# A change to a kernel

A Trainium2 kernel in Tile. Each change is traced through the code before it is run; then its result is given, and at the end why.

## The inputs

From the reference program:

~~~python
D_MODEL = 1024
BATCH = 1
SEQ = 1024
DEPTH = 1
N_META = 16
BLOCK = 128
PAD_FRONT = BLOCK - N_META
NORM_EPS = 1e-6
NEG = -1e30
SSD_HEADDIM = 64
SSD_HEADS = 16
SSD_INNER = SSD_HEADS * SSD_HEADDIM
SSD_GROUPS = 2
SSD_STATE = 128
SSD_CONV = 4
SSD_CONV_DIM = SSD_INNER + 2 * SSD_GROUPS * SSD_STATE
ATT_HEADS = 8
ATT_HEAD_DIM = 64
ATT_QK = ATT_HEADS * 2 * ATT_HEAD_DIM
ATT_V = ATT_HEADS * 2 * ATT_HEAD_DIM
D_FF = ((8 * D_MODEL // 3 + 255) // 256) * 256
SPLIT_SIZES = [SSD_INNER,
               SSD_CONV_DIM,
               SSD_HEADS,
               ATT_QK, ATT_QK, ATT_V,
               2 * D_MODEL]
IN_COLS = sum(SPLIT_SIZES)
SPLIT_POINTS = list(np.cumsum(SPLIT_SIZES)[:-1])
kernel_name = "hybrid_ssd_diffattn_gated_block"
_drawn_inputs = setup_inputs
def setup_inputs(seed: int = 0) -> dict:
    key = jax.random.key(seed)
    ks = jax.random.split(key, 24)
    f32 = jnp.float32
    nrm = lambda k, shp, s: jax.random.normal(k, shp, f32) * s
    dt0 = jnp.exp(jax.random.uniform(ks[9], (DEPTH, SSD_HEADS), f32)
                  * (math.log(0.1) - math.log(0.001)) + math.log(0.001))
    return {
        "x": nrm(ks[0], (BATCH, SEQ, D_MODEL), 1.0),
        "meta_tokens": nrm(ks[1], (N_META, D_MODEL), 1.0),
        "norm_mix_g": 1.0 + nrm(ks[2], (DEPTH, D_MODEL), 0.02),
        "w_in": nrm(ks[3], (DEPTH, D_MODEL, IN_COLS), D_MODEL ** -0.5),
        "gate_bias": nrm(ks[4], (DEPTH, 2 * D_MODEL), 0.01),
        "conv_w": nrm(ks[5], (DEPTH, SSD_CONV_DIM, SSD_CONV), SSD_CONV ** -0.5),
        "conv_b": nrm(ks[6], (DEPTH, SSD_CONV_DIM), 0.01),
        "dt_bias": dt0 + jnp.log(-jnp.expm1(-dt0)),
        "a_log": jnp.log(jax.random.uniform(ks[7], (DEPTH, SSD_HEADS), f32, 1.0, 16.0)),
        "d_skip": 1.0 + nrm(ks[8], (DEPTH, SSD_HEADS), 0.1),
        "ssd_norm_g": 1.0 + nrm(ks[10], (DEPTH, SSD_INNER), 0.02),
        "lambda_q1": nrm(ks[11], (DEPTH, ATT_HEAD_DIM), 0.1),
        "lambda_k1": nrm(ks[12], (DEPTH, ATT_HEAD_DIM), 0.1),
        "lambda_q2": nrm(ks[13], (DEPTH, ATT_HEAD_DIM), 0.1),
        "lambda_k2": nrm(ks[14], (DEPTH, ATT_HEAD_DIM), 0.1),
        "subln_g": 1.0 + nrm(ks[15], (DEPTH, 2 * ATT_HEAD_DIM), 0.02),
        "w_ssd_branch": nrm(ks[16], (DEPTH, SSD_INNER, D_MODEL), SSD_INNER ** -0.5),
        "w_attn_branch": nrm(ks[17], (DEPTH, ATT_V, D_MODEL), ATT_V ** -0.5),
        "w_out": nrm(ks[18], (DEPTH, D_MODEL, D_MODEL), D_MODEL ** -0.5),
        "norm_ffn_g": 1.0 + nrm(ks[19], (DEPTH, D_MODEL), 0.02),
        "w_gate_ffn": nrm(ks[20], (DEPTH, D_MODEL, D_FF), D_MODEL ** -0.5),
        "w_up_ffn": nrm(ks[21], (DEPTH, D_MODEL, D_FF), D_MODEL ** -0.5),
        "w_down_ffn": nrm(ks[22], (DEPTH, D_FF, D_MODEL), D_FF ** -0.5),
        "norm_final_g": 1.0 + nrm(ks[23], (D_MODEL,), 0.02),
    }
def setup_inputs(seed=0):
    import zlib
    import numpy as np
    out = dict(_drawn_inputs(seed))
    spreads = {}
    factors = {'norm_mix_g': 2.734,
     'gate_bias': 8.0,
     'conv_b': 7.863,
     'ssd_norm_g': 59.685,
     'lambda_k2': 3.793,
     'subln_g': 71.462,
     'norm_ffn_g': 13.052,
     'norm_final_g': 24.397,
     'd_skip': 40.682}
    for name, (base, spread) in spreads.items():
        noise = np.random.default_rng([zlib.crc32(name.encode()), seed]).standard_normal(out[name].shape)
        drawn = base * np.exp(spread * noise) if base else spread * noise
        out[name] = __import__('jax').numpy.asarray(drawn.astype(out[name].dtype))
    for name, factor in factors.items():
        out[name] = (out[name] * factor).astype(out[name].dtype)
    return out
~~~

## The kernel

This version passes the check below. Parts that the changes do not touch are left out, as marked.

~~~python
import math
from contextlib import ExitStack
import concourse.bass as bass
import concourse.tile as tile
from concourse import mybir
from concourse.masks import make_identity
from concourse._compat import with_exitstack
F32 = mybir.dt.float32
F32R = mybir.dt.float32r
AF = mybir.ActivationFunctionType
ALU = mybir.AluOpType
AX = mybir.AxisListType
PSUM = bass.MemoryType.PSUM
DRAM = bass.MemoryType.DRAM
P = 128
D = 1024
SEQ = 1024
NM = 16
L = SEQ + NM
NK = D // P
NT = SEQ // P
NC = NT + 1
H = 16
HD = 64
AH = 8
FF = 2816
NF = FF // P
EPS = 1e-6
LAM_INIT = 0.8 - 0.6 * math.exp(-0.3 * 0)
C_Z, C_XBC, C_DT = 0, 1024, 2560
C_Q, C_K, C_V, C_G = 2576, 3600, 4624, 5648
NG1 = 11
SCB = 3
FILL_AT = (2, 4, 6)
ALL_CH = ((0, 346), (346, 346), (692, 348))
TOK_CH = ((NM, 512), (NM + 512, 512))
# ... lines 37 to 44 left out
):
# ... lines 46 to 48 left out
    cp = ctx.enter_context(tc.tile_pool(name="cp", bufs=1))
    st = ctx.enter_context(tc.tile_pool(name="st", bufs=1))
    pp = ctx.enter_context(tc.tile_pool(name="pp", bufs=1, space=PSUM))
    dp = ctx.enter_context(tc.tile_pool(name="dp", bufs=1, space=DRAM))
    seq = [0]
    def nm(s):
        seq[0] += 1
        return f"{s}_{seq[0]}"
    def psum(tag, bufs):
        return pp.tile([P, 512], F32, tag=tag, name=nm(tag), bufs=bufs)
    def ps_mm():
        return psum("mm", 2)
    def ps_sc():
        return psum("sc", SCB)
    def ps_tp():
        return psum("tp", 2)
    def ps_av():
        return psum("av", 4 - SCB)
    def dram(shape, name):
        return dp.tile(shape, F32, name=name, tag=name)
    def split_w(src, pool, nraw, nhi, nlo, shape):
        raw = (pool if nraw else st).tile(shape, F32, tag="raw", name=nm("raw"), bufs=nraw or 2)
        nc.sync.dma_start(raw, src)
        hi = pool.tile(shape, F32R, tag="whi", name=nm("whi"), bufs=nhi)
        nc.scalar.copy(hi, raw)
        lo = pool.tile(shape, F32R, tag="wlo", name=nm("wlo"), bufs=nlo)
        nc.gpsimd.tensor_tensor(out=lo, in0=raw, in1=hi.bitcast(F32), op=ALU.subtract)
        return hi, lo
    def load_w(w, c0):
        src = w[:, c0 : c0 + P].rearrange("(k p) c -> p k c", p=P)
        return split_w(src, st, 2, 2, 2, [P, NK, P])
    def load_kh(src, pool, eng=None):
        raw = st.tile([P, 4, 256], F32, tag="raw", name=nm("raw"), bufs=2)
        nc.sync.dma_start(raw, src.rearrange("(k p) c -> p k c", p=P))
        hi = pool.tile([P, 4, 256], F32R, tag="whi", name=nm("whi"), bufs=2)
        nc.scalar.copy(hi, raw)
        lo = pool.tile([P, 4, 256], F32R, tag="wlo", name=nm("wlo"), bufs=2)
        (eng or nc.gpsimd).tensor_tensor(
            out=lo, in0=raw, in1=hi.bitcast(F32), op=ALU.subtract
        )
        return hi, lo
    def mm3(ps, lh, ll, rh, rl, first, last):
        nc.tensor.matmul(ps, lh, rh, start=first, stop=False)
        nc.tensor.matmul(ps, ll, rh, start=False, stop=False)
        nc.tensor.matmul(ps, lh, rl, start=False, stop=last)
    ident = cp.tile([P, P], F32, name="ident")
    make_identity(nc, ident)
    ones2 = cp.tile([P, 2], F32, name="ones2")
    nc.vector.memset(ones2, 1.0)
    mhalf = cp.tile([P, 8], F32, name="mhalf")
    nc.vector.memset(mhalf, -0.5)
    def rsqrt_col(dst, src, mul, eps):
        n = dst.shape[1]
        nc.vector.tensor_scalar(
            out=dst, in0=src, scalar1=mul, scalar2=eps, op0=ALU.mult, op1=ALU.add
        )
        nc.gpsimd.tensor_tensor(out=dst, in0=dst, in1=mhalf[: dst.shape[0], :n], op=ALU.pow)
    z_d = dram([SEQ, D], "z_d")
    acs_d = dram([NT, H, P], "acs_d")
    y_d = dram([SEQ, D], "y_d")
    ya_d = dram([D, SEQ], "ya_d")
    gt_d = dram([2 * D, SEQ], "gt_d")
    ga_d = dram([D, SEQ], "ga_d")
    h_d = dram([SEQ, D], "h_d")
    rs_d = dram([AH, NT, P], "rs_d")
    u_pool = tc.tile_pool(name="u_pool", bufs=1, side="right")
    up = u_pool.__enter__()
    uTh = up.tile([P, NK, L], F32R, name="uTh")
    uTl = up.tile([P, NK, L], F32R, name="uTl")
    PR_FFN, PR_SSD, PR_GB, PR_CB, PR_SUB, NPR = 0, 8, 16, 32, 44, 45
    par = cp.tile([P, NPR], F32, name="par")
    w_in2 = w_in[0]
    def load_z(n, kh, pool, eng=None):
        src = w_in2[kh * 512 : (kh + 1) * 512, C_Z + n * 256 : C_Z + (n + 1) * 256]
        return load_kh(src, pool, eng)
    def z_quarter(n, ws):
        for tp in range(NT // 2):
            ps = ps_mm()
            for j in range(2):
                o = NM + (2 * tp + j) * P
                for k in range(NK):
                    wh, wl = ws[k // 4]
                    mm3(
                        ps[:, j * 256 : (j + 1) * 256], uTh[:, k, o : o + P],
                        uTl[:, k, o : o + P], wh[:, k % 4, :], wl[:, k % 4, :],
                        k == 0, k == NK - 1,
                    )
            t = st.tile([P, 512], F32, tag="gt", name=nm("zt"), bufs=2)
            nc.scalar.activation(t, ps, AF.Tanh, scale=0.5)
            nc.vector.scalar_tensor_tensor(
                out=t, in0=t, scalar=1.0, in1=ps, op0=ALU.add, op1=ALU.mult
            )
            nc.sync.dma_start(
# ... lines 142 to 146 left out
    with tc.tile_pool(name="prep", bufs=1) as pr:
        gmx = pr.tile([P, D], F32, name="gmx")
        prow = pr.tile([NPR, P], F32, name="prow")
        xm = pr.tile([NM, D], F32, name="xm")
        xts = []
        def load_x(tb):
            xt = pr.tile([P, D], F32, tag="xt", name=nm("xt"), bufs=8)
            nc.sync.dma_start(xt, x2[tb * P : (tb + 1) * P, :])
            xts.append(xt)
# ... lines 156 to 162 left out
        for src, r0, n in (
            (norm_ffn_g, PR_FFN, 8), (ssd_norm_g, PR_SSD, 8),
            (gate_bias, PR_GB, 16), (conv_b, PR_CB, 12), (subln_g, PR_SUB, 1),
        ):
            nc.sync.dma_start(prow[r0 : r0 + n, :], src[0].rearrange("(r c) -> r c", c=P))
        def u_rows(xt, rows, o):
            xn = pr.tile([P, D], F32, tag="xn", name=nm("xn"), bufs=2)
            ss = pr.tile([P, 2], F32, tag="ss", name=nm("ss"), bufs=4)
# ... lines 171 to 200 left out
        z_quarter(0, zw0)
    def proj_T(c0, chunks, evac, psf=ps_mm):
        wh, wl = load_w(w_in2, c0)
        for o, w in chunks:
            ps = psf()
            for k in range(NK):
                mm3(
                    ps[:, :w], wh[:, k, :], wl[:, k, :], uTh[:, k, o : o + w],
                    uTl[:, k, o : o + w], k == 0, k == NK - 1,
                )
            evac(ps, o, w)
    def gates_block(b):
        def evac(ps, o, w):
            gt = st.tile([P, 512], F32, tag="gt", name=nm("gt"), bufs=2)
            nc.scalar.activation(gt, ps, AF.Tanh, scale=0.5, bias=gbh[:, b : b + 1])
            nc.sync.dma_start(gt_d[b * P : (b + 1) * P, o - NM : o - NM + w], gt)
        proj_T(C_G + b * P, TOK_CH, evac)
    gbh = cp.tile([P, 16], F32, name="gbh")
# ... lines 219 to 221 left out
    g08 = cp.tile([P, 1], F32, name="g08")
# ... lines 223 to 226 left out
    with tc.tile_pool(name="ssd", bufs=1, reuse_waits="tile") as sp:
        def t4(name):
            return sp.tile([P, L + 3], F32, tag="t4", name=nm(name), bufs=5)
        def t2(name, tag="t2", bufs=4):
            return sp.tile([P, 512], F32, tag=tag, name=nm(name), bufs=bufs)
        tri = sp.tile([P, P], F32, name="tri")
# ... lines 233 to 243 left out
        cwh = sp.tile([P, 12, 4], F32, name="cwh")
        nc.sync.dma_start(cwh, conv_w[0].rearrange("(b p) k -> p b k", p=P))
        nc.vector.tensor_scalar(out=cwh, in0=cwh, scalar1=0.5, scalar2=None, op0=ALU.mult)
        cbh = sp.tile([P, 12], F32, name="cbh")
# ... lines 248 to 250 left out
        dtb = sp.tile([P, H], F32, name="dtb")
        nc.sync.dma_start(dtb, dt_bias[0].partition_broadcast(P))
        aex = sp.tile([P, H], F32, name="aex")
        nc.sync.dma_start(aex, a_log[0].partition_broadcast(P))
        nc.scalar.activation(aex, aex, AF.Exp)
        dsk = sp.tile([P, H], F32, name="dsk")
        nc.sync.dma_start(dsk, d_skip[0].partition_broadcast(P))
        wdr = sp.tile([P, NK, H], F32, name="wdr")
        nc.sync.dma_start(wdr, w_in2[:, C_DT : C_DT + H].rearrange("(k p) c -> p k c", p=P))
        zer = sp.tile([P, NK, H], F32, name="zer")
        nc.vector.memset(zer, 0.0)
        wd = sp.tile([P, NK, 4 * H], F32R, name="wd")
# ... lines 263 to 268 left out
        fold = sp.tile([4 * H, H], F32, name="fold")
# ... lines 270 to 272 left out
        def time_steps():
# ... lines 274 to 289 left out
            def small(name):
                return sp.tile([P, NC, H], F32, tag=name, name=name)
# ... lines 292 to 351 left out
        xs = sp.tile([P, NC, D], F32, name="xs")
        bT = sp.tile([P, 2, L], F32, name="bT")
        cT = sp.tile([P, 2, L], F32, name="cT")
        bk = sp.tile([P, NC, 256], F32, name="bk")
# ... lines 356 to 402 left out
        for c in range(NC):
            R = NM if c == 0 else P
# ... lines 405 to 411 left out
            for g in range(2):
# ... lines 413 to 426 left out
                snew = sp.tile([P, 512], F32, tag="state", name=nm("state"), bufs=4)
# ... lines 428 to 444 left out
            cbm = sp.tile([P, 2, P], F32, tag="cbm", name=nm("cbm"), bufs=2)
# ... lines 446 to 495 left out
    with tc.tile_pool(name="att", bufs=1, reuse_waits="tile") as ap:
        base = ap.tile([P, L], F32, name="base")
# ... lines 498 to 505 left out
        lq = ap.tile([P, 4, HD], F32, name="lq")
# ... lines 507 to 509 left out
        lam = ap.tile([P, 4], F32, name="lam")
# ... lines 511 to 519 left out
        vms = [ap.tile([P, P], F32R, name=f"vm{i}") for i in range(2)]
        ams = [ap.tile([P, 256], F32R, name=f"am{i}") for i in range(2)]
# ... lines 522 to 525 left out
        kls = [[ap.tile([P, L], F32R, name=f"kl{i}{c}") for c in range(2)] for i in range(2)]
# ... lines 527 to 537 left out
        for h in range(AH):
            slope = 2.0 ** (-(h + 1))
            qsc = HD ** -0.5 / slope
            q0 = ap.tile([P, SEQ], F32R, tag="q0", name=nm("q0"), bufs=2)
            q1 = ap.tile([P, SEQ], F32R, tag="q1", name=nm("q1"), bufs=2)
            k0 = ap.tile([P, L], F32R, tag="k0", name=nm("k0"), bufs=2)
            k1 = ap.tile([P, L], F32R, tag="k1", name=nm("k1"), bufs=2)
            kl = kls[h % 2]
            vT = ap.tile([P, L], F32, tag="vT", name=nm("vT"), bufs=1)
            vh = ap.tile([P, NT, P], F32R, tag="vh", name=nm("vh"), bufs=2)
            vl = ap.tile([P, NT, P], F32R, tag="vl", name=nm("vl"), bufs=2)
            def evac_q(ps, o, w):
                o -= NM
                for t, s, r in ((q0, 0, 64), (q1, 64, 0)):
                    hi = t[s : s + 64, o : o + w]
                    nc.scalar.activation(hi, ps[s : s + 64, :w], AF.Copy, scale=qsc)
                    nc.vector.scalar_tensor_tensor(
                        out=t[r : r + 64, o : o + w], in0=ps[s : s + 64, :w], scalar=qsc,
                        in1=hi.bitcast(F32), op0=ALU.mult, op1=ALU.subtract,
                    )
            def evac_k(ps, o, w):
                for t, s, low in ((k0, 0, kl[0]), (k1, 64, kl[1])):
                    hi = t[s : s + 64, o : o + w]
                    nc.scalar.copy(hi, ps[s : s + 64, :w])
                    nc.vector.tensor_tensor(
                        out=low[s : s + 64, o : o + w], in0=ps[s : s + 64, :w],
                        in1=hi.bitcast(F32), op=ALU.subtract,
                    )
# ... lines 566 to 595 left out
            c0 = ap.tile([P, NT], F32, tag="c0", name=nm("c0"), bufs=2)
            ms = ap.tile([P, NT], F32, tag="ms", name=nm("ms"), bufs=2)
            for pr2 in range(NT // 2):
                arows = []
                for i in (2 * pr2, 2 * pr2 + 1):
                    W = NM + (i + 1) * P
# ... lines 602 to 606 left out
                    mx = ap.tile([P, 8], F32, tag="mx", name=nm("mx"), bufs=4)
                    sm = ap.tile([P, 4], F32, tag="sm", name=nm("sm"), bufs=4)
                    sts = []
                    for comp, (qt, kt) in enumerate(((q0, k0), (q1, k1))):
                        S = ap.tile([P, L], F32, tag="S", name=nm("S"), bufs=6)
# ... lines 612 to 652 left out
                for gi, grp in enumerate(groups):
# ... lines 654 to 676 left out
                    ath = ap.tile([P, 512], F32R, tag="ath", name=nm("ath"), bufs=2)
                    atl = ap.tile([P, 512], F32R, tag="atl", name=nm("atl"), bufs=2)
# ... lines 679 to 689 left out
                oT = ap.tile([P, 256], F32, tag="oT", name=nm("oT"), bufs=2)
                nc.scalar.copy(oT, po[:, :256])
                nc.sync.dma_start(ya_d[h * P : (h + 1) * P, qs2], oT)
                sq = ap.tile([P, 256], F32, tag="sq", name=nm("sq"), bufs=1)
# ... lines 694 to 706 left out
            rsT = ap.tile([NT, P], F32, tag="rsT", name=nm("rsT"), bufs=1)
            nc.vector.tensor_copy(rsT, prs[:NT, :P])
            nc.sync.dma_start(rs_d[h], rsT)
    pool_a = tc.tile_pool(name="pool_a", bufs=1, reuse_waits="tile")
    ap2 = pool_a.__enter__()
    wk_pool = tc.tile_pool(name="wk", bufs=1, reuse_waits="tile")
    wk = wk_pool.__enter__()
    brp = tc.tile_pool(name="brp", bufs=1, reuse_waits="tile")
    mp = brp.__enter__()
    def t1k(name, tag):
        return mp.tile([P, SEQ], F32, tag=tag, name=nm(name), bufs=2)
    def load_ya(pool):
        th = pool.tile([P, NK, SEQ], F32R, tag="h", name=nm("sh"))
        tl = pool.tile([P, NK, SEQ], F32R, tag="l", name=nm("sl"))
        for k in range(NK):
            raw = t1k("braw", "y")
            nc.sync.dma_start(raw, ya_d[k * P : (k + 1) * P, :])
            rb = t1k("rb", "zz")
            nc.sync.dma_start(rb, rs_d[k].rearrange("b q -> (b q)").partition_broadcast(P))
            nc.vector.scalar_tensor_tensor(
                out=raw, in0=raw, scalar=g08, in1=rb, op0=ALU.mult, op1=ALU.mult
            )
            nc.scalar.copy(th[:, k, :], raw)
            nc.vector.tensor_tensor(
                out=tl[:, k, :], in0=raw, in1=th[:, k, :].bitcast(F32), op=ALU.subtract
            )
        return th, tl
    for f in fill:
        f()
    YA = load_ya(ap2)
    u_pool.__exit__(None, None, None)
    pool_b = tc.tile_pool(name="pool_b", bufs=1, side="right", reuse_waits="tile")
    bp = pool_b.__enter__()
    yzh = bp.tile([P, NK, SEQ], F32R, tag="h", name="yzh")
    yzl = bp.tile([P, NK, SEQ], F32R, tag="l", name="yzl")
    def norm_yz(tb):
        ts = slice(tb * P, (tb + 1) * P)
        y = t1k("y", "y")
        nc.sync.dma_start(y, y_d[ts, :])
        zz = t1k("zz", "zz")
        nc.sync.dma_start(zz, z_d[ts, :])
        ss = mp.tile([P, 2], F32, tag="ss", name=nm("ss"), bufs=2)
        nc.vector.tensor_tensor(out=y, in0=y, in1=zz, op=ALU.mult)
        nc.scalar.activation(zz, y, AF.Square, accum_out=ss[:, 0:1])
        rsqrt_col(ss[:, 1:2], ss[:, 0:1], 1.0 / D, 4.0 * EPS)
        nc.vector.tensor_scalar(
            out=y, in0=y, scalar1=ss[:, 1:2], scalar2=None, op0=ALU.mult
        )
        for q in range(2):
            pt = ps_tp()
            for j in range(4):
                b = 4 * q + j
                nc.tensor.transpose(pt[:, j * P : (j + 1) * P], y[:, b * P : (b + 1) * P], ident)
            gq = par[:, PR_SSD + 4 * q : PR_SSD + 4 * q + 4]
            z3 = zz[:, q * 512 : (q + 1) * 512].rearrange("p (j t) -> p j t", t=P)
            nc.vector.tensor_tensor(
                out=z3, in0=pt.rearrange("p (j t) -> p j t", t=P),
                in1=gq.unsqueeze(2).to_broadcast([P, 4, P]), op=ALU.mult,
            )
            hi = yzh[:, 4 * q : 4 * q + 4, ts]
            nc.scalar.copy(hi, z3)
            nc.vector.tensor_tensor(
                out=yzl[:, 4 * q : 4 * q + 4, ts], in0=z3, in1=hi.bitcast(F32), op=ALU.subtract
            )
    def branch(w, dbk, th, tl, evac):
        wh, wl = load_w(w, dbk * P)
        for t in range(2):
            ts = slice(t * 512, t * 512 + 512)
            ps = ps_mm()
            for k in range(NK):
                mm3(
                    ps, wh[:, k, :], wl[:, k, :], th[:, k, ts], tl[:, k, ts], k == 0,
                    k == NK - 1,
                )
            evac(ps, ts)
    yah, yal = YA
    for b in range(8):
        tg = t1k("tg", "tg")
        nc.sync.dma_start(tg, gt_d[D + b * P : D + (b + 1) * P, :])
        def evac(ps, ts):
            nc.vector.scalar_tensor_tensor(
                out=tg[:, ts], in0=tg[:, ts], scalar=1.0, in1=ps, op0=ALU.add, op1=ALU.mult
            )
        branch(w_attn_branch[0], b, yah, yal, evac)
        nc.sync.dma_start(ga_d[b * P : (b + 1) * P, :], tg)
        if b < 4:
            norm_yz(2 * b)
            norm_yz(2 * b + 1)
    mh = ap2.tile([P, NK, SEQ], F32R, tag="h", name="mh")
    ml = ap2.tile([P, NK, SEQ], F32R, tag="l", name="ml")
    for b in range(8):
# ... lines 798 to 800 left out
        nc.sync.dma_start(ga, ga_d[b * P : (b + 1) * P, :])
        def evac(ps, ts):
            nc.vector.scalar_tensor_tensor(
                out=tg[:, ts], in0=tg[:, ts], scalar=1.0, in1=ps, op0=ALU.add, op1=ALU.mult
            )
            nc.vector.tensor_tensor(out=tg[:, ts], in0=tg[:, ts], in1=ga[:, ts], op=ALU.add)
            nc.scalar.copy(mh[:, b, ts], tg[:, ts])
            nc.vector.tensor_tensor(
                out=ml[:, b, ts], in0=tg[:, ts], in1=mh[:, b, ts].bitcast(F32), op=ALU.subtract
            )
        branch(w_ssd_branch[0], b, yzh, yzl, evac)
    brp.__exit__(None, None, None)
    u2h, u2l = [], []
    with tc.tile_pool(name="wop", bufs=1, reuse_waits="tile") as wp:
        for t in range(2):
            hts = []
            for j in range(4):
                tok = (4 * t + j) * P
                ht = wp.tile([P, D], F32, tag="ht", name=nm("ht"), bufs=6)
                nc.sync.dma_start(ht, x2[tok : tok + P, :])
                hts.append(ht)
            for n in range(4):
                ws = []
                for kh in range(2):
                    src = w_out[0][kh * 512 : (kh + 1) * 512, n * 256 : (n + 1) * 256]
                    ws.append(load_kh(src, (st, wk)[kh]))
                for jp in range(2):
                    ps = (ps_mm, ps_sc)[jp]()
                    for j in range(2):
                        o = (4 * t + 2 * jp + j) * P
                        for k in range(NK):
                            wh, wl = ws[k // 4]
                            mm3(
                                ps[:, j * 256 : (j + 1) * 256], mh[:, k, o : o + P],
                                ml[:, k, o : o + P], wh[:, k % 4, :], wl[:, k % 4, :], k == 0,
                                k == NK - 1,
                            )
                    for j in range(2):
                        hc = hts[2 * jp + j][:, n * 256 : (n + 1) * 256]
                        nc.vector.scalar_tensor_tensor(
                            out=hc, in0=ps[:, j * 256 : (j + 1) * 256], scalar=0.5, in1=hc,
                            op0=ALU.mult, op1=ALU.add,
                        )
            u2 = bp.tile([P, 2, NK, 512], F32R, tag="h" if t == 0 else "l", name=nm("u2"))
            uh, ul = u2[:, 0], u2[:, 1]
            u2h.append(uh)
            u2l.append(ul)
            for j in range(4):
                tok = (4 * t + j) * P
                ht = hts[j]
                nc.sync.dma_start(h_d[tok : tok + P, :], ht)
                xn = wp.tile([P, D], F32, tag="xn", name=nm("xn"), bufs=1)
                ss = wp.tile([P, 2], F32, tag="ss", name=nm("ss"), bufs=4)
                nc.scalar.activation(xn, ht, AF.Square, accum_out=ss[:, 0:1])
                rsqrt_col(ss[:, 1:2], ss[:, 0:1], 1.0 / D, EPS)
                nc.vector.tensor_scalar(
                    out=ht, in0=ht, scalar1=ss[:, 1:2], scalar2=None, op0=ALU.mult
                )
            for k in range(NK):
                pt = ps_tp()
                for j in range(4):
                    nc.tensor.transpose(
                        pt[:, j * P : (j + 1) * P], hts[j][:, k * P : (k + 1) * P], ident
                    )
                g = par[:, PR_FFN + k : PR_FFN + k + 1]
                nc.scalar.activation(uh[:, k, :], pt, AF.Copy, scale=g)
                nc.vector.scalar_tensor_tensor(
                    out=ul[:, k, :], in0=pt, scalar=g, in1=uh[:, k, :].bitcast(F32),
                    op0=ALU.mult, op1=ALU.subtract,
                )
    wk_pool.__exit__(None, None, None)
    pool_a.__exit__(None, None, None)
    with tc.tile_pool(name="ffn", bufs=1, reuse_waits="tile") as fp:
        hid = []
        for f in range(NF):
            gh, gl = ahead if f == 1 else load_w(w_gate_ffn[0], f * P)
            uh, ul = load_w(w_up_ffn[0], f * P)
            if f == 0:
                src = w_gate_ffn[0][:, P : 2 * P].rearrange("(k p) c -> p k c", p=P)
                ahead = split_w(src, fp, 0, 1, 1, [P, NK, P])
            hd = fp.tile([P, SEQ], F32, tag=f"hid{f}", name=nm("hid"))
            hid.append(hd)
            for t in range(2):
                pg = ps_mm()
                for k in range(NK):
                    mm3(pg, gh[:, k, :], gl[:, k, :], u2h[t][:, k, :], u2l[t][:, k, :], k == 0,
                        k == NK - 1)
                pu = ps_sc()
                for k in range(NK):
                    mm3(pu, uh[:, k, :], ul[:, k, :], u2h[t][:, k, :], u2l[t][:, k, :], k == 0,
                        k == NK - 1)
                hs = hd[:, t * 512 : (t + 1) * 512]
                nc.scalar.activation(hs, pg, AF.Silu)
                nc.vector.tensor_tensor(out=hs, in0=hs, in1=pu, op=ALU.mult)
        pool_b.__exit__(None, None, None)
        with tc.tile_pool(name="dn", bufs=1, side="right", reuse_waits="tile") as dn:
            gf = fp.tile([P, D], F32, name="gf")
            nc.sync.dma_start(gf, norm_final_g.partition_broadcast(P))
            for t in range(2):
                accs = [ps_mm(), ps_mm(), ps_sc(), ps_sc(), ps_sc(), ps_tp(), ps_tp(), ps_av()]
                for f0 in range(0, NF, 2):
                    ops = []
                    for f in (f0, f0 + 1):
                        src = w_down_ffn[0][f * P : (f + 1) * P, :].rearrange(
                            "p (a c) -> p a c", c=P
                        )
                        if t == 1 and f0 == NF - 2:
                            wh, wl = split_w(src, dn, 0, 2, 2, [P, NK, P])
                        else:
                            wh, wl = split_w(src, st, 2, 2, 2, [P, NK, P])
                        wh = wh.rearrange("p a c -> p (a c)")
                        wl = wl.rearrange("p a c -> p (a c)")
                        ah = fp.tile([P, 512], F32R, tag="ah", name=nm("ah"), bufs=3)
                        al = fp.tile([P, 512], F32R, tag="al", name=nm("al"), bufs=3)
                        hs = hid[f][:, t * 512 : (t + 1) * 512]
                        nc.scalar.copy(ah, hs)
                        nc.vector.tensor_tensor(
                            out=al, in0=hs, in1=ah.bitcast(F32), op=ALU.subtract
                        )
                        ops.append((f, wh, wl, ah, al))
                    order = [(o, j) for o in ops for j in range(4)]
                    if f0 == NF - 2:
                        order = [(o, j) for j in range(4) for o in ops]
                    for (f, wh, wl, ah, al), j in order:
                        for n in range(2):
                            mm3(
                                accs[2 * j + n], ah[:, j * P : (j + 1) * P],
                                al[:, j * P : (j + 1) * P], wh[:, n * 512 : (n + 1) * 512],
                                wl[:, n * 512 : (n + 1) * 512], f == 0, f == NF - 1,
                            )
                hrs = []
                for j in range(4):
                    tok = (4 * t + j) * P
                    ht = dn.tile([P, D], F32, tag="hr", name=nm("hr"), bufs=5)
                    nc.sync.dma_start(ht, h_d[tok : tok + P, :])
                    hrs.append(ht)
                def fin_add(j):
                    ht = hrs[j]
                    for n in range(2):
                        hc = ht[:, n * 512 : (n + 1) * 512]
                        nc.vector.tensor_tensor(out=hc, in0=hc, in1=accs[2 * j + n], op=ALU.add)
                    jk = dn.tile([P, D], F32, tag="jk", name=nm("jk"), bufs=4)
                    ss = dn.tile([P, 4], F32, tag="ss", name=nm("ss"), bufs=4)
                    for n in range(2):
                        cs = slice(n * 512, (n + 1) * 512)
                        nc.scalar.activation(
                            jk[:, cs], ht[:, cs], AF.Square, scale=D ** -0.5,
                            accum_out=ss[:, n : n + 1],
                        )
                    nc.vector.scalar_tensor_tensor(
# ... lines 951 to 953 left out
                    nc.gpsimd.tensor_tensor(
                        out=ss[:, 3:4], in0=ss[:, 2:3], in1=mhalf[:, 0:1], op=ALU.pow
                    )
                    for n in range(2 * t):
                        cs = slice(n * 512, (n + 1) * 512)
                        (nc.vector, nc.gpsimd)[n if j < 3 else 0].tensor_tensor(
                            out=ht[:, cs], in0=ht[:, cs], in1=gf[:, cs], op=ALU.mult
                        )
                    return ht, jk, ss
                def fin_out(j, ht, jk, ss):
                    tok = (4 * t + j) * P
                    for n in range(2):
                        cs = slice(n * 512, (n + 1) * 512)
                        if t == 0:
                            nc.vector.scalar_tensor_tensor(
                                out=jk[:, cs], in0=ht[:, cs], scalar=ss[:, 3:4], in1=gf[:, cs],
                                op0=ALU.mult, op1=ALU.mult,
                            )
                        elif n == 0:
                            nc.vector.tensor_scalar(
                                out=jk[:, cs], in0=ht[:, cs], scalar1=ss[:, 3:4], scalar2=None,
                                op0=ALU.mult,
                            )
                        else:
                            nc.scalar.activation(
                                jk[:, cs], ht[:, cs], AF.Copy, scale=ss[:, 3:4]
                            )
                        nc.sync.dma_start(out2[tok : tok + P, cs], jk[:, cs])
                held = fin_add(0)
                for j in range(1, 4):
                    nxt = fin_add(j)
                    fin_out(j - 1, *held)
                    held = nxt
                fin_out(3, *held)
TC_KW = {"schedule_with_timeline_sim": True}
_INS = [
    "x", "meta_tokens", "norm_mix_g", "w_in", "gate_bias", "conv_w", "conv_b", "dt_bias",
    "a_log", "d_skip", "ssd_norm_g", "lambda_q1", "lambda_k1", "lambda_q2", "lambda_k2",
    "subln_g", "w_ssd_branch", "w_attn_branch", "w_out", "norm_ffn_g", "w_gate_ffn",
    "w_up_ffn", "w_down_ffn", "norm_final_g",
]
_OUTS = [((1, 1024, 1024), "float32")]
def kernel(**inputs):
    import numpy as _np
    import concourse.bacc as _bacc
    import concourse.tile as _tile
    from concourse import mybir as _mybir
    from concourse.bass_utils import run_bass_kernel_spmd as _run
    nc = _bacc.Bacc("TRN2", target_bir_lowering=False, num_devices=1)
    arrays, args = {}, []
    for name in _INS:
        a = _np.ascontiguousarray(inputs[name])
        arrays[f"in_{name}_dram"] = a
        args.append(
            nc.dram_tensor(
# ... lines 1009 to 1011 left out
    for i, (shape, dtype) in enumerate(_OUTS):
        dt = _mybir.dt.from_np(_np.dtype(dtype))
        args.append(nc.dram_tensor(f"out_{i}_dram", shape, dt, kind="ExternalOutput").ap())
    with _tile.TileContext(nc, **TC_KW) as tc:
        tile_hybrid_block(tc, *args)
    r = _run(nc, [arrays], core_ids=[0])
    return r.results[0]["out_0_dram"]
~~~

## The check

Each version is built for the chip and then run in the instruction-level simulator with its race detector on. The run must end, and the outputs must be finite and agree with the reference within bounds. A version can fail by a data race, a semaphore race, a deadlock, NaN or inf, wrong values, a read of memory that it has not written, or a refusal by the build. The simulator fills memory that was never written with NaN and refuses most reads of bytes that still belong to an earlier tile. Tile gives a tile its slot at its first write; tiles of one tag take their slots in the order in which the code first writes them, while other ready work may be reordered; a deadlock over slots is found when the kernel is built.

## Change 1, to the kernel above

~~~diff
--- before.py
+++ after.py
@@ -110,6 +110,7 @@
     gt_d = dram([2 * D, SEQ], "gt_d")
     ga_d = dram([D, SEQ], "ga_d")
     h_d = dram([SEQ, D], "h_d")
+    hid_d = dram([FF, SEQ], "hid_d")
     rs_d = dram([AH, NT, P], "rs_d")
     u_pool = tc.tile_pool(name="u_pool", bufs=1, side="right")
     up = u_pool.__enter__()
@@ -738,7 +739,7 @@
     pool_b = tc.tile_pool(name="pool_b", bufs=1, side="right", reuse_waits="tile")
     bp = pool_b.__enter__()
     yzh = bp.tile([P, NK, SEQ], F32R, tag="h", name="yzh")
-    yzl = bp.tile([P, NK, SEQ], F32R, tag="l", name="yzl")
+    yzl = [bp.tile([P, 4, SEQ], F32R, tag="l", name=f"yzl{q}", bufs=2) for q in range(2)]
     def norm_yz(tb):
         ts = slice(tb * P, (tb + 1) * P)
         y = t1k("y", "y")
@@ -766,7 +767,7 @@
             hi = yzh[:, 4 * q : 4 * q + 4, ts]
             nc.scalar.copy(hi, z3)
             nc.vector.tensor_tensor(
-                out=yzl[:, 4 * q : 4 * q + 4, ts], in0=z3, in1=hi.bitcast(F32), op=ALU.subtract
+                out=yzl[q][:, :, ts], in0=z3, in1=hi.bitcast(F32), op=ALU.subtract
             )
     def branch(w, dbk, th, tl, evac):
         wh, wl = load_w(w, dbk * P)
@@ -775,11 +776,11 @@
             ps = ps_mm()
             for k in range(NK):
                 mm3(
-                    ps, wh[:, k, :], wl[:, k, :], th[:, k, ts], tl[:, k, ts], k == 0,
+                    ps, wh[:, k, :], wl[:, k, :], th[:, k, ts], tl[k // 4][:, k % 4, ts], k == 0,
                     k == NK - 1,
                 )
             evac(ps, ts)
-    yah, yal = YA
+    yah, yal = YA[0], (YA[1][:, 0:4], YA[1][:, 4:8])
     for b in range(8):
         tg = t1k("tg", "tg")
         nc.sync.dma_start(tg, gt_d[D + b * P : D + (b + 1) * P, :])
@@ -810,13 +811,25 @@
             )
         branch(w_ssd_branch[0], b, yzh, yzl, evac)
     brp.__exit__(None, None, None)
-    u2h, u2l = [], []
+    ffn_pool = tc.tile_pool(name="ffn", bufs=1, reuse_waits="tile")
+    fp = ffn_pool.__enter__()
+    KH = NK // 2
+    def parts(name, src, i):
+        return src[:, 2 * i], src[:, 2 * i + 1]
+    t1b = bp.tile([P, 4, KH, 512], F32R, tag="h", name="t1b")
+    B11, B4 = parts("B11", t1b, 0), parts("B4", t1b, 1)
+    u2f = bp.tile([P, NK, 512], F32, tag="l", name="u2f", bufs=2)
+    comb = {}
+    def split_to(dst, src, eng):
+        hi, lo = dst
+        nc.scalar.copy(hi, src)
+        eng.tensor_tensor(out=lo, in0=src, in1=hi.bitcast(F32), op=ALU.subtract)
     with tc.tile_pool(name="wop", bufs=1, reuse_waits="tile") as wp:
         for t in range(2):
             hts = []
             for j in range(4):
                 tok = (4 * t + j) * P
-                ht = wp.tile([P, D], F32, tag="ht", name=nm("ht"), bufs=6)
+                ht = wp.tile([P, D], F32, tag="ht", name=nm("ht"), bufs=5)
                 nc.sync.dma_start(ht, x2[tok : tok + P, :])
                 hts.append(ht)
             for n in range(4):
@@ -841,60 +854,192 @@
                             out=hc, in0=ps[:, j * 256 : (j + 1) * 256], scalar=0.5, in1=hc,
                             op0=ALU.mult, op1=ALU.add,
                         )
-            u2 = bp.tile([P, 2, NK, 512], F32R, tag="h" if t == 0 else "l", name=nm("u2"))
-            uh, ul = u2[:, 0], u2[:, 1]
-            u2h.append(uh)
-            u2l.append(ul)
             for j in range(4):
                 tok = (4 * t + j) * P
                 ht = hts[j]
                 nc.sync.dma_start(h_d[tok : tok + P, :], ht)
-                xn = wp.tile([P, D], F32, tag="xn", name=nm("xn"), bufs=1)
-                ss = wp.tile([P, 2], F32, tag="ss", name=nm("ss"), bufs=4)
-                nc.scalar.activation(xn, ht, AF.Square, accum_out=ss[:, 0:1])
-                rsqrt_col(ss[:, 1:2], ss[:, 0:1], 1.0 / D, EPS)
+                jk = st.tile([P, 512], F32, tag="gt", name=nm("jk"), bufs=2)
+                ss = wp.tile([P, 4], F32, tag="ss", name=nm("ss"), bufs=4)
+                for n in range(2):
+                    nc.scalar.activation(
+                        jk, ht[:, n * 512 : (n + 1) * 512], AF.Square, accum_out=ss[:, n : n + 1]
+                    )
+                nc.vector.tensor_tensor(
+                    out=ss[:, 2:3], in0=ss[:, 0:1], in1=ss[:, 1:2], op=ALU.add
+                )
+                rsqrt_col(ss[:, 3:4], ss[:, 2:3], 1.0 / D, EPS)
                 nc.vector.tensor_scalar(
-                    out=ht, in0=ht, scalar1=ss[:, 1:2], scalar2=None, op0=ALU.mult
-                )
-            for k in range(NK):
+                    out=ht, in0=ht, scalar1=ss[:, 3:4], scalar2=None, op0=ALU.mult
+                )
+            def u2T(k):
                 pt = ps_tp()
                 for j in range(4):
                     nc.tensor.transpose(
                         pt[:, j * P : (j + 1) * P], hts[j][:, k * P : (k + 1) * P], ident
                     )
-                g = par[:, PR_FFN + k : PR_FFN + k + 1]
-                nc.scalar.activation(uh[:, k, :], pt, AF.Copy, scale=g)
+                return pt, par[:, PR_FFN + k : PR_FFN + k + 1]
+            def direct(dst, ki, pt, g):
+                hi, lo = dst[0][:, ki, :], dst[1][:, ki, :]
+                nc.scalar.activation(hi, pt, AF.Copy, scale=g)
                 nc.vector.scalar_tensor_tensor(
-                    out=ul[:, k, :], in0=pt, scalar=g, in1=uh[:, k, :].bitcast(F32),
+                    out=lo, in0=pt, scalar=g, in1=hi.bitcast(F32), op0=ALU.mult,
+                    op1=ALU.subtract,
+                )
+            def combine(dst, ki, emit):
+                tmp = st.tile([P, 512], F32, tag="gt", name=nm("cs"), bufs=2)
+                emit(tmp)
+                split_to((dst[0][:, ki, :], dst[1][:, ki, :]), tmp, nc.gpsimd)
+            if t == 0:
+                for k in range(NK):
+                    pt, g = u2T(k)
+                    nc.scalar.activation(u2f[:, k, :], pt, AF.Copy, scale=g)
+                    if k < KH:
+                        direct(B11, k, pt, g)
+                for ki in range(KH):
+                    combine(
+                        B4, ki,
+                        lambda tmp: nc.vector.tensor_tensor(
+                            out=tmp, in0=u2f[:, KH + ki, :], in1=u2f[:, ki, :], op=ALU.subtract
+                        ),
+                    )
+                continue
+            t2a = ap2.tile([P, 4, KH, 512], F32R, tag="h", name="t2a")
+            B22, B3 = parts("B22", t2a, 0), parts("B3", t2a, 1)
+            cs = []
+            for ki in range(KH):
+                c = wp.tile([P, 2, 512], F32, tag="ht", name=nm("c"), bufs=5)
+                cs.append(c)
+                for half in range(2):
+                    pt, g = u2T(half * KH + ki)
+                    nc.scalar.activation(c[:, half, :], pt, AF.Copy, scale=g)
+                    if half:
+                        direct(B22, ki, pt, g)
+            for ki in range(KH):
+                combine(
+                    B3, ki,
+                    lambda tmp: nc.vector.tensor_tensor(
+                        out=tmp, in0=cs[ki][:, 0, :], in1=cs[ki][:, 1, :], op=ALU.subtract
+                    ),
+                )
+            t2b = ap2.tile([P, 4, KH, 512], F32R, tag="l", name="t2b")
+            B1, B6 = parts("B1", t2b, 0), parts("B6", t2b, 1)
+            for dst, half in ((B1, 1), (B6, 0)):
+                for ki in range(KH):
+                    combine(
+                        dst, ki,
+                        lambda tmp: nc.vector.tensor_tensor(
+                            out=tmp, in0=u2f[:, ki, :], in1=cs[ki][:, half, :], op=ALU.add
+                        ),
+                    )
+            b7 = [
+                [wk.tile([P, 2, 512], F32R, tag=tag, name=nm("b7"), bufs=2) for _ in range(2)]
+                for tag in ("whi", "wlo")
+            ]
+            for ki in range(KH):
+                tmp = st.tile([P, 512], F32, tag="gt", name=nm("cs"), bufs=2)
+                nc.vector.scalar_tensor_tensor(
+                    out=tmp, in0=cs[ki][:, 1, :], scalar=-1.0, in1=u2f[:, KH + ki, :],
                     op0=ALU.mult, op1=ALU.subtract,
                 )
-    wk_pool.__exit__(None, None, None)
-    pool_a.__exit__(None, None, None)
-    with tc.tile_pool(name="ffn", bufs=1, reuse_waits="tile") as fp:
-        hid = []
-        for f in range(NF):
-            gh, gl = ahead if f == 1 else load_w(w_gate_ffn[0], f * P)
-            uh, ul = load_w(w_up_ffn[0], f * P)
-            if f == 0:
-                src = w_gate_ffn[0][:, P : 2 * P].rearrange("(k p) c -> p k c", p=P)
-                ahead = split_w(src, fp, 0, 1, 1, [P, NK, P])
-            hd = fp.tile([P, SEQ], F32, tag=f"hid{f}", name=nm("hid"))
-            hid.append(hd)
-            for t in range(2):
-                pg = ps_mm()
-                for k in range(NK):
-                    mm3(pg, gh[:, k, :], gl[:, k, :], u2h[t][:, k, :], u2l[t][:, k, :], k == 0,
-                        k == NK - 1)
-                pu = ps_sc()
-                for k in range(NK):
-                    mm3(pu, uh[:, k, :], ul[:, k, :], u2h[t][:, k, :], u2l[t][:, k, :], k == 0,
-                        k == NK - 1)
-                hs = hd[:, t * 512 : (t + 1) * 512]
-                nc.scalar.activation(hs, pg, AF.Silu)
-                nc.vector.tensor_tensor(out=hs, in0=hs, in1=pu, op=ALU.mult)
+                split_to(
+                    (b7[0][ki // 2][:, ki % 2, :], b7[1][ki // 2][:, ki % 2, :]), tmp, nc.gpsimd
+                )
+    kvw = lambda b: [(b[0][:, ki, :], b[1][:, ki, :]) for ki in range(KH)]
+    BV = {1: kvw(B1), 2: kvw(B11), 3: kvw(B3), 4: kvw(B4), 5: kvw(B22), 6: kvw(B6)}
+    BV[7] = [(b7[0][ki // 2][:, ki % 2, :], b7[1][ki // 2][:, ki % 2, :]) for ki in range(KH)]
+    with tc.tile_pool(name="ffw", bufs=1, reuse_waits="tile") as fw:
+        def weights7(w, pair):
+            r = []
+            for kh in range(2):
+                t = st.tile([P, 4, 256], F32, tag="raw", name=nm("raw"), bufs=2)
+                nc.sync.dma_start(
+                    t,
+                    w[kh * 512 : (kh + 1) * 512, pair * 256 : (pair + 1) * 256].rearrange(
+                        "(k p) c -> p k c", p=P
+                    ),
+                )
+                r.append(t)
+            A11, A21 = r[0][:, :, 0:P], r[0][:, :, P : 2 * P]
+            A12, A22 = r[1][:, :, 0:P], r[1][:, :, P : 2 * P]
+            def two(pool, tags):
+                ts = [pool.tile([P, 2, KH, P], F32R, tag=t, name=nm(t), bufs=2) for t in tags]
+                return [(ts[0][:, i], ts[1][:, i]) for i in range(2)]
+            def one():
+                return tuple(
+                    fp.tile([P, KH, P], F32R, tag=t, name=nm(t), bufs=3) for t in ("hi1", "lo1")
+                )
+            s21 = two(st, ("whi", "wlo"))
+            s67 = two(fw, ("hi67", "lo67"))
+            out = {}
+            def combo(i, dst, a, b, op):
+                tmp = st.tile([P, KH, P], F32, tag="gt", name=nm("sm"), bufs=2)
+                nc.vector.tensor_tensor(out=tmp, in0=a, in1=b, op=op)
+                split_to(dst, tmp, nc.gpsimd)
+                out[i] = dst
+            def plain(i, a):
+                out[i] = one()
+                split_to(out[i], a, nc.gpsimd)
+            combo(2, s21[0], A21, A22, ALU.add)
+            plain(4, A22)
+            combo(5, one(), A11, A12, ALU.add)
+            plain(3, A11)
+            combo(1, s21[1], A11, A22, ALU.add)
+            combo(6, s67[0], A21, A11, ALU.subtract)
+            combo(7, s67[1], A22, A12, ALU.subtract)
+            return out
+        def product(ps, A, i, first):
+            ah, al = A[i]
+            for ki in range(KH):
+                bh, bl = BV[i][ki]
+                for n, (a, b) in enumerate(((ah, bh), (al, bh), (ah, bl))):
+                    nc.tensor.matmul(
+                        ps, a[:, ki, :], b, start=first and ki == 0 and n == 0,
+                        stop=ki == KH - 1 and n == 2, skip_group_check=True,
+                    )
+        T1, T2 = slice(0, 512), slice(512, SEQ)
+        vtt = nc.vector.tensor_tensor
+        def half_ffn(A, T, X, Y, Z, V, first_pair):
+            s = T[:, 1, T2]
+            product(X, A, 2, True)
+            nc.scalar.copy(T[:, 1, T1], X)
+            if first_pair:
+                yield
+            product(Y, A, 5, True)
+            vtt(out=s, in0=Y, in1=T[:, 1, T1], op=ALU.add)
+            product(X, A, 4, False)
+            vtt(out=T[:, 0, T1], in0=X, in1=s, op=ALU.subtract)
+            product(Y, A, 3, False)
+            vtt(out=s, in0=Y, in1=s, op=ALU.subtract)
+            product(Z, A, 1, True)
+            vtt(out=s, in0=Z, in1=s, op=ALU.add)
+            product(V, A, 6, True)
+            vtt(out=s, in0=V, in1=s, op=ALU.add)
+            product(Z, A, 7, False)
+            vtt(out=T[:, 0, T1], in0=Z, in1=T[:, 0, T1], op=ALU.add)
+        for pair in range(NF // 2):
+            gu = bp.tile([P, 2, 2, SEQ], F32, tag="l", name=nm("gu"), bufs=2)
+            G, U = gu[:, 0], gu[:, 1]
+            banks = (ps_mm(), ps_mm(), ps_sc(), ps_sc()), (ps_sc(), ps_tp(), ps_tp(), ps_av())
+            A = weights7(w_gate_ffn[0], pair)
+            X, Y, Z, V = banks[0]
+            list(half_ffn(A, G, X, Y, Z, V, False))
+            nc.scalar.activation(G[:, 1, T1], X, AF.Silu)
+            nc.scalar.activation(G[:, 0, T2], Y, AF.Silu)
+            nc.scalar.activation(G[:, 1, T2], G[:, 1, T2], AF.Silu)
+            nc.scalar.activation(G[:, 0, T1], G[:, 0, T1], AF.Silu)
+            A = weights7(w_up_ffn[0], pair)
+            X, Y, Z, V = banks[1]
+            list(half_ffn(A, U, X, Y, Z, V, False))
+            vtt(out=G[:, 1, T1], in0=G[:, 1, T1], in1=X, op=ALU.mult)
+            vtt(out=G[:, 0, T2], in0=G[:, 0, T2], in1=Y, op=ALU.mult)
+            vtt(out=G[:, 1, T2], in0=G[:, 1, T2], in1=U[:, 1, T2], op=ALU.mult)
+            vtt(out=G[:, 0, T1], in0=G[:, 0, T1], in1=U[:, 0, T1], op=ALU.mult)
+            nc.sync.dma_start(
+                hid_d[2 * pair * P : (2 * pair + 2) * P, :].rearrange("(f p) t -> p f t", p=P), G
+            )
         pool_b.__exit__(None, None, None)
         with tc.tile_pool(name="dn", bufs=1, side="right", reuse_waits="tile") as dn:
-            gf = fp.tile([P, D], F32, name="gf")
+            gf = dn.tile([P, D], F32, name="gf")
             nc.sync.dma_start(gf, norm_final_g.partition_broadcast(P))
             for t in range(2):
                 accs = [ps_mm(), ps_mm(), ps_sc(), ps_sc(), ps_sc(), ps_tp(), ps_tp(), ps_av()]
@@ -910,9 +1055,12 @@
                             wh, wl = split_w(src, st, 2, 2, 2, [P, NK, P])
                         wh = wh.rearrange("p a c -> p (a c)")
                         wl = wl.rearrange("p a c -> p (a c)")
-                        ah = fp.tile([P, 512], F32R, tag="ah", name=nm("ah"), bufs=3)
-                        al = fp.tile([P, 512], F32R, tag="al", name=nm("al"), bufs=3)
-                        hs = hid[f][:, t * 512 : (t + 1) * 512]
+                        ah = fp.tile([P, 512], F32R, tag="hi1", name=nm("ah"), bufs=3)
+                        al = fp.tile([P, 512], F32R, tag="lo1", name=nm("al"), bufs=3)
+                        hs = st.tile([P, 512], F32, tag="gt", name=nm("hs"), bufs=2)
+                        nc.sync.dma_start(
+                            hs, hid_d[f * P : (f + 1) * P, t * 512 : (t + 1) * 512]
+                        )
                         nc.scalar.copy(ah, hs)
                         nc.vector.tensor_tensor(
                             out=al, in0=hs, in1=ah.bitcast(F32), op=ALU.subtract
@@ -985,6 +1133,9 @@
                     fin_out(j - 1, *held)
                     held = nxt
                 fin_out(3, *held)
+    ffn_pool.__exit__(None, None, None)
+    wk_pool.__exit__(None, None, None)
+    pool_a.__exit__(None, None, None)
 TC_KW = {"schedule_with_timeline_sim": True}
 _INS = [
     "x", "meta_tokens", "norm_mix_g", "w_in", "gate_bias", "conv_w", "conv_b", "dt_bias",
~~~

### Trace

**1. Hunks in order.**
- `hid_d` is added, DRAM [2816, 1024].
- `yzl` becomes two [P,4,1024] tiles in `bp` tag "l", `bufs=2`. `norm_yz`, `branch` and `yal` index it by k // 4.
- Pool `ffn` opens before `wop`. `t1b` goes in `bp` "h", `u2f` in `bp` "l".
- `ht` drops from 6 to 5 bufs.
- The w_out tail now uses `jk` (`st` "gt"), a four-column `ss`, `u2T`, `direct` and `combine`. At t = 1 it adds `t2a` and `t2b` (`ap2` "h" and "l"), four `c` tiles (`wp` "ht", `bufs=5`) and `b7` (`wk`).
- The FFN becomes seven products per pair for each of the gate and up weights, with `weights7`, pool `ffw`, eight PSUM banks and `gu` tiles. Results go to `hid_d`.
- `gf` moves to `dn`. `ah`/`al` use tags "hi1"/"lo1", and `hs` is loaded from `hid_d`.
- The exits of `ffn`, `wk` and `pool_a` move to the end.

**2. yzl split.** Each half is 4·1024·4 = 16 KiB, and two make the former 32 KiB. `norm_yz` writes `yzl[0]` at q = 0, then `yzl[1]` at q = 1, matching tile order. At k = 0 `branch` reads `tl[0][:, 0]`, at k = 5 `tl[1][:, 1]`, at k = 7 `tl[1][:, 3]`. `yal` is a pair of slices of `YA[1]` with the same meaning. Closed.

**3. Buffers reused for B.** `t1b` is 4·4·512·4 = 32 KiB, the size of `yzh`, whose last reader is the `w_ssd_branch` matmuls that come before. `u2f` takes one 16 KiB "l" slot. `t2a` and `t2b` take over `mh` and `ml`, which are last read by the t = 1 w_out matmuls, earlier in the code. None of these needs a slot from a tile whose readers come later.

**4. Space at the w_out phase.**
- `st`: raw 8192 + whi 8192 + wlo 8192 + gt 4096 = 28672.
- `pool_a` 65536, `bp` 65536, `wk` 16384.
- `ffn`: 2·3·2048 = 12288. `wop`: 5·4096 = 20480 plus `ss`, about 128.
- The printed `cp` tiles come to about 900.

The sum is near 209,900. The Trainium skill's SBUF page gives about 208 KiB usable, 212,992, so roughly 3 KiB is left. Some lines near the `cp` tiles are left out. On the printed lines it fits.

**5. The ht ring, t = 0.** Tag "ht" in `wp` has 5 slots of 4096 bytes. The t = 0 loop loads four `ht` tiles into slots 0–3. Their last readers are the `u2T(k)` transposes, k = 0..7. Each `pt` takes one of two "tp" banks and is drained by an activation into `u2f` (and `direct` for k < 4). Neither destination uses "ht". The trips therefore finish and slots 0–3 come free.

**6. The ht ring, loads of t = 1.** `ht` j = 0 can take slot 4 early. j = 1..3 wait for releases from t = 0, which step 5 shows do arrive. Four slots are now held by `hts`, and one is free. The w_out additions and the normalisation work in place, so no further slot is taken.

**7. The ht ring, c tiles of t = 1.** The question is whether four `c` tiles fit beside four live `hts`:

`c = wp.tile([P, 2, 512], F32, tag="ht", name=nm("c"), bufs=5)`

Trip ki = 0: `u2T(0)` and `u2T(4)` fill two tp banks. `nc.scalar.activation(c[:, half, :], pt, AF.Copy, scale=g)` first writes `c0`, which takes the fifth slot. The banks drain. All five slots are now occupied: `hts[0..3]` and `c0`.

Trip ki = 1: `u2T(1)` fills one tp bank. Its activation is the first write of `c1` and needs a sixth slot. Which tile could give one up? `c0` stays live: `cs[ki][:, 0, :]` and `cs[ki][:, 1, :]` are read later for B3, B1, B6 and b7. Each `hts[j]` is read by every `u2T`, because the body transposes `hts[j][:, k * P : (k + 1) * P]` for all four j. k = 5, 2, 6, 3 and 7 are still to come.

**8. Can reordering release hts first?** To free any `ht`, all eight transpose groups of t = 1 must run. Each needs a "tp" bank, and `ps_tp` has `bufs` 2. `u2T(1)` holds one bank until `c1` is written. `u2T(5)` can take the other, and its own reader also writes `c1`. `u2T(2)` then needs a third bank. The waits close: `c1` waits for an `ht` release, that waits for `u2T(2)`, `u2T(6)`, `u2T(3)` and `u2T(7)`, those wait for a tp bank, and the bank waits for the write into `c1`.

Could `c1` be written before some t = 1 `ht` holds a slot? No: its value comes from transposes of all four `hts`. Could B3 consume `c0` early and release it? Its B1, B6 and b7 uses remain, and b7 lies after `t2b`, which reuses `ml`. Even with `c0` released, `c1` would give the same shortage one trip later: five slots against four `hts` plus further live tiles. The cycle holds on every schedule.

**9. Remaining places: algebra.** B4 = B21−B11, B3 = B12−B22, B1 = B11+B22, B6 = B11+B12 and b7 = −(B21+B22). This last is paired with A22−A12. The outputs are X = M2+M4, Y = M5+M3, s = M1−M2+M3+M6 and T[:,0,T1] = M1+M7+M4−M5. These are Strassen's four quadrants. The lambdas are called at once inside `combine`, so late binding is harmless.

**10. Remaining places: PSUM and pools.** Banks used are mm 2, sc 3, tp 2, av 1 = 8, first written in tag order. `product(X, A, 4, False)` adds onto set bits in its own bank, and the Trainium skill's PSUM page allows a synchronised read of a partial sum. Every `vtt` takes at most one PSUM input, and gpsimd touches only SBUF. "hi1"/"lo1" have three tiles per `weights7` against 3 bufs. `gu` has 16 KiB slots, and `u2f` releases its slot after b7. Left-side exits run ffw, ffn, wk, pool_a, the reverse of opening. `hid_d` rows are written for each pair before `hs` reads them. No second fault is seen.

**11. Weighing.** The arithmetic and the later pipeline look sound, and the tight space sum fits on the printed lines. The certain fault is the shared "ht" tag with 5 slots, needing at least six tiles at trip ki = 1 of t = 1 while the two tp banks block the only releases. No ordering avoids it, so the expected outcome is a slot deadlock reported when the kernel is built.

Verdict before the run: it deadlocks (chance of passing: 4 in 100).

### Result

The version deadlocked.

~~~text
DeadlockException: Deadlock detected!
Tile raw_1953_12619 (needed by I-12620, InstDMACopy from kernel.py::955) is waiting for a slot of tag 'raw' of pool 'st' (bufs=2); all of that tag's slots are held by raw_1936_12486, raw_1937_12488.
Tile c_1898_12359 (needed by I-12365, InstActivation from kernel.py::914) is waiting for a slot of tag 'ht' of pool 'wop' (bufs=5); all of that tag's slots are held by c_1895_12344, ht_1851_11843, ht_1852_11845, ht_1853_11847, ht_1854_11849.
Tile tp_1902_12375 (needed by I-12376, InstMatmult from kernel.py::877) is waiting for a slot of tag 'tp' of pool 'pp' (bufs=2); all of that tag's slots are held by tp_1899_12360, tp_1900_12366.
If the tiles on a line above must be live at the same time, raise bufs= for their tag or give some of them another tag.
  line 1166, in kernel: with _tile.TileContext(nc, **TC_KW) as tc:
~~~

## Trying a fix

Steps 7 and 8 found this: `c_1898` is `c1`, denied a sixth "ht" slot while `c_1895` and `ht_1851` to `ht_1854` hold five; `tp_1899` and `tp_1900` block `tp_1902`. The repair needs 16 KiB for four `c` beside four `ht`; `bp` "l" has one such slot beside `u2f`.

~~~diff
--- before.py
+++ after.py
@@ -906,8 +906,8 @@
             t2a = ap2.tile([P, 4, KH, 512], F32R, tag="h", name="t2a")
             B22, B3 = parts("B22", t2a, 0), parts("B3", t2a, 1)
-            cs = []
+            ct = bp.tile([P, KH, 2, 512], F32, tag="l", name=nm("c"), bufs=2)
+            cs = [ct[:, ki] for ki in range(KH)]
             for ki in range(KH):
-                c = wp.tile([P, 2, 512], F32, tag="ht", name=nm("c"), bufs=5)
-                cs.append(c)
+                c = cs[ki]
                 for half in range(2):
                     pt, g = u2T(half * KH + ki)
~~~

The four `c` become one tile of 4·2·512·4 = 16384 bytes, the size of the "l" slot that `yzl[1]` gives up before `w_out` starts. The transposes then drain without any `ht` release, and no pool grows. The first two `gu` tiles wait for `u2f` and the new tile, both last read for b7, before any product, so no cycle returns. The waiting `raw_1953` should clear as a consequence. What remains is a fault in the seven products that the deadlock hid. Chance of passing: 83 in 100.

The patched version passed the check.

The pass confirms that the tag "ht" was the only fault the check finds, and that `raw_1953` waited as a consequence; the patched version was not run on a chip. The patch cures the fault and keeps the seven products. No fault in the seven products showed, so the one named above as what remains was only a risk. No printed line needs the same change.

## Why change 1 failed

A tile takes its slot at its first write, as the statement of the check says, and tiles of one tag share that tag's slots, as the message shows. A tile whose release depends on that write cannot supply the slot. In the earlier passing kernel the tag "ht" held only `hts`, with six slots and no `c`, so draining a transpose never asked for one.

On a chip. The build stops while the instructions are being ordered, so no program exists and nothing reaches a chip.

The trace in hindsight. Steps 7 and 8 decided it, and the message bears them out. The aside in step 8 supposes that `c0` alone is released: were each `c` released before the next was written, five slots would do; it is the later reads of `cs` that keep them live. Step 4's printed lines recount to 208,896 bytes before `ss` and `cp`; the patch leaves that sum as it was, and the patched version was built, so it fits. The pass also bears out steps 9 and 10, within the bounds of the check. The trace named no second fault, and none showed.

To carry over. When a change puts a new tile under an existing tag, lowers the tag's `bufs` or lengthens the life of its tiles, count the tiles of that tag alive together at each first write, and check whether the tiles that must be released can finish without that write.
